# A change to a kernel

A Trainium2 kernel in Tile. Each change is traced through the code before it is run; then its result is given, and at the end why.

## The inputs

From the reference program:

~~~python
D_MODEL = 1024
BATCH = 1
SEQ = 2048
DEPTH = 2
HEAD_DIM = 64
N_HEADS = D_MODEL // HEAD_DIM
MEM_LEN = 256
MEM_HEADS = 4
SB_HEADS = (N_HEADS - MEM_HEADS) // 2
DIFF_HEADS = (N_HEADS - MEM_HEADS) // 2
DIFF_QK_DIM = HEAD_DIM // 2
DIFF_V_DIM = 2 * DIFF_QK_DIM
SWA_Q_HEADS = N_HEADS - MEM_HEADS
SWA_KV_HEADS = SWA_Q_HEADS // 4
SWA_GROUP = SWA_Q_HEADS // SWA_KV_HEADS
WINDOW = 128
BLOCK = 128
ROPE_THETA = 500000.0
ROPE_FRACTION = 4
MIX_WIDTH = N_HEADS * HEAD_DIM
DEEPNORM_ALPHA = (2 * DEPTH) ** 0.25
DEEPNORM_BETA = (8 * DEPTH) ** -0.25
LN_EPS = 1e-5
NEG_BIG = -1e30
N_EVEN = (DEPTH + 1) // 2
N_ODD = DEPTH // 2
EVEN_WIDTHS = (SB_HEADS * HEAD_DIM, SB_HEADS * HEAD_DIM, SB_HEADS * HEAD_DIM,
               DIFF_HEADS * 2 * DIFF_QK_DIM, DIFF_HEADS * 2 * DIFF_QK_DIM, DIFF_HEADS * DIFF_V_DIM,
               MEM_HEADS * HEAD_DIM, MIX_WIDTH)
EVEN_VALUE_SLOTS = (2, 5)
ODD_VALUE_SLOTS = (2,)
EVEN_IN = sum(EVEN_WIDTHS)
ODD_IN = sum(ODD_WIDTHS)
def setup_inputs(seed: int = 0) -> dict:
    key = jax.random.key(seed)
    ks = jax.random.split(key, 16)
    def nrm(k, shape, std):
        return std * jax.random.normal(k, shape, jnp.float32)
    fan = D_MODEL ** -0.5
    x = nrm(ks[0], (BATCH, SEQ, D_MODEL), 1.0)
    mem = nrm(ks[1], (BATCH, MEM_LEN, D_MODEL), 1.0)
    offsets = jax.random.randint(ks[2], (BATCH, 1), 0, 4096, dtype=jnp.int32)
    positions = offsets + jnp.arange(SEQ, dtype=jnp.int32)[None, :]
    memkv_scale = jnp.concatenate([jnp.ones((MEM_HEADS * HEAD_DIM,), jnp.float32),
                                   jnp.full((MEM_HEADS * HEAD_DIM,), DEEPNORM_BETA, jnp.float32)])
    out_std = MIX_WIDTH ** -0.5 * DEEPNORM_BETA
    return {
        'x': x,
        'mem': mem,
        'positions': positions,
        'w_in_even': nrm(ks[3], (N_EVEN, D_MODEL, EVEN_IN), fan) * _col_scale(EVEN_WIDTHS, EVEN_VALUE_SLOTS),
        'w_memkv_even': nrm(ks[4], (N_EVEN, D_MODEL, 2 * MEM_HEADS * HEAD_DIM), fan) * memkv_scale,
        'diff_lambda_even': nrm(ks[5], (N_EVEN, 4, DIFF_QK_DIM), 0.1),
        'diff_subln_even': 1.0 + nrm(ks[6], (N_EVEN, DIFF_V_DIM), 0.02),
        'w_out_even': nrm(ks[7], (N_EVEN, MIX_WIDTH, D_MODEL), out_std),
        'ln_g_even': 1.0 + nrm(ks[8], (N_EVEN, D_MODEL), 0.02),
        'ln_b_even': nrm(ks[9], (N_EVEN, D_MODEL), 0.02),
        'w_in_odd': nrm(ks[10], (N_ODD, D_MODEL, ODD_IN), fan) * _col_scale(ODD_WIDTHS, ODD_VALUE_SLOTS),
        'w_memkv_odd': nrm(ks[11], (N_ODD, D_MODEL, 2 * MEM_HEADS * HEAD_DIM), fan) * memkv_scale,
        'sinks_odd': nrm(ks[12], (N_ODD, SWA_Q_HEADS), 0.5),
        'w_out_odd': nrm(ks[13], (N_ODD, MIX_WIDTH, D_MODEL), out_std),
        'ln_g_odd': 1.0 + nrm(ks[14], (N_ODD, D_MODEL), 0.02),
        'ln_b_odd': nrm(ks[15], (N_ODD, D_MODEL), 0.02),
    }
def setup_inputs(seed=0):
    import zlib
    import numpy as np
    out = dict(_drawn_inputs(seed))
    spreads = {}
    factors = {'mem': 7.758,
     'w_memkv_even': 8.0,
     'diff_lambda_even': 8.0,
     'diff_subln_even': 8.0,
     'ln_g_even': 3.0,
     'ln_b_even': 2.848,
     'w_memkv_odd': 8.0,
     'sinks_odd': 64.0,
     'w_out_odd': 3.693,
     'ln_g_odd': 8.247,
     'ln_b_odd': 8.228}
    for name, (base, spread) in spreads.items():
        noise = np.random.default_rng([zlib.crc32(name.encode()), seed]).standard_normal(out[name].shape)
        drawn = base * np.exp(spread * noise) if base else spread * noise
        out[name] = jnp.asarray(drawn.astype(out[name].dtype))
    for name, factor in factors.items():
        out[name] = (out[name] * factor).astype(out[name].dtype)
    return out
~~~

## The kernel

This version passes the check below. Parts that the changes do not touch are left out, as marked.

~~~python
import math
from contextlib import ExitStack, contextmanager
import concourse.bass as bass
import concourse.tile as tile
from concourse import mybir
F32 = mybir.dt.float32
F32R = mybir.dt.float32r
BF16 = mybir.dt.bfloat16
I32 = mybir.dt.int32
AF = mybir.ActivationFunctionType
ALU = mybir.AluOpType
AX = mybir.AxisListType
S = 2048
D = 1024
P = 128
NB = S // P
TC = 512
NT = S // TC
NEG = -1e30
# ... lines 20 to 53 left out
class Net:
    def __init__(self, ctx, tc, ins, out):
# ... lines 56 to 59 left out
        self.sb = ctx.enter_context(tc.tile_pool(name="sb", bufs=1))
# ... lines 61 to 64 left out
    def nm(self, base):
        self.n += 1
        return f"{base}_{self.n}"
    @contextmanager
    def phase(self, bufs, banks, side="left"):
        with ExitStack() as ctx:
            layer = {k: (n, ctx.enter_context(self.tc.tile_pool(name=self.nm("p" + k), bufs=1, side=side, reuse_waits="tile")))
                     for k, n in bufs.items()}
            if banks:
                ps = ctx.enter_context(self.tc.tile_pool(name=self.nm("pp"), bufs=1, space=bass.MemoryType.PSUM, reuse_waits="tile"))
                layer.update({"ps" + k: (n, ps) for k, n in banks.items()})
            self.layers.append(layer)
            yield
            self.layers.remove(layer)
    def pool(self, tag):
        return next((layer[tag] for layer in reversed(self.layers) if tag in layer), None)
    def t(self, tag, dt=F32, shape=None):
        width = {"big": 2048, "wo": 1024, "row": 2176, "ex": 2048, "w": 1024, "rx": 1024, "gb": 1024, "kv": 2048}.get(tag, 512)
        n, pool = self.pool(tag)
        return pool.tile([P, width] if shape is None else shape, dt, tag=tag, bufs=n, name=self.nm(tag))
    def psum(self, tag, shape=None):
        n, pool = self.pool("ps" + tag)
        return pool.tile([P, 512] if shape is None else shape, F32, tag=tag, bufs=n, name=self.nm("ps" + tag))
    def tiny(self, w=8, dt=F32, tag="tiny", bufs=12):
        return self.sb.tile([P, w], dt, tag=tag, bufs=bufs, name=self.nm(tag))
# ... lines 90 to 93 left out
        k = self.turns.get(key, 0)
        self.turns[key] = k + 1
        return pattern[k % len(pattern)]
    def evac(self, out, in_, pattern="AV"):
        if self.turn(pattern, pattern) == "A":
            self.nc.scalar.copy(out, in_)
        else:
            self.nc.vector.tensor_copy(out, in_)
    def consts(self):
        nc, sb = self.nc, self.sb
        self.ident = sb.tile([P, P], F32, name="ident")
# ... lines 105 to 114 stand in the diff
        nc.vector.memset(self.halfpi, math.pi / 2)
        self.zero = sb.tile([P, 1], F32, name="zero")
        nc.vector.memset(self.zero, 0.0)
        self.mhalf = sb.tile([P, 8], F32, name="mhalf")
        nc.vector.memset(self.mhalf, -0.5)
        dl = self.t("c2")
        self.dma(dl[:, :128], self.i["dl"].partition_broadcast(P))
        pr = self.t("c2")[:, :64]
        dlv = dl[:, :128].rearrange("p (a b c) -> p a b c", a=2, b=2)
        nc.vector.tensor_mul(pr.rearrange("p (a c) -> p a c", a=2), dlv[:, :, 0, :], dlv[:, :, 1, :])
        sm = self.tiny(2)
# ... lines 126 to 128 left out
        self.nlam = sb.tile([P, 1], F32, name="nlam")
        nc.vector.tensor_sub(self.nlam, ex[:, 1:2], ex[:, 0:1])
        nc.vector.tensor_scalar_add(self.nlam, self.nlam, -LAMBDA_INIT)
        self.subg = sb.tile([P, 1], F32, name="subg")
# ... lines 133 to 136 left out
        self.nsink = sb.tile([P, 12], F32, name="nsink")
        self.dma(self.nsink, self.i["sinks"].partition_broadcast(P))
        nc.vector.tensor_scalar_mul(self.nsink, self.nsink, -1.0)
    def load_mask(self, k, place):
        t = self.t("c2")
        self.dma(t[:, :P], self.i["consts"][k])
        self.nc.vector.tensor_copy(self.mask[:, place * P:place * P + P], t[:, :P])
    def rope_tables(self, k, sink):
        nc = self.nc
        for t in range(NT):
            posi = self.t("c2", I32)
            self.dma(posi, self.i["pos"][t * TC:(t + 1) * TC].partition_broadcast(P))
            ang = self.t("c2")
            nc.vector.tensor_copy(ang, posi)
            nc.vector.tensor_scalar_mul(ang, ang, self.freq[:, k:k + 1])
            n = self.t("c2")
            nc.vector.tensor_scalar(n, ang, 1.0 / TWO_PI, MAGIC, ALU.mult, ALU.add)
            nc.vector.tensor_scalar_add(n, n, -MAGIC)
            for c in (C1, C2, C3):
                nc.vector.scalar_tensor_tensor(ang, n, -c, ang, ALU.mult, ALU.add)
# ... lines 157 to 164 left out
    def wtile_steps(self, src, n, eng):
        nc = self.nc
        raw = self.t("raw" if self.pool("raw") else "w", F32, [P, 1024])
        hi, lo = self.t("w", F32R), self.t("w", F32R)
        def fill(k):
            sl = slice(k * 1024 // n, (k + 1) * 1024 // n)
            self.dma(raw[:, sl], src[:, sl])
            nc.scalar.copy(hi[:, sl], raw[:, sl])
            eng.tensor_sub(lo[:, sl], raw[:, sl], hi[:, sl].bitcast(F32))
        return (tuple(x.rearrange("p (c f) -> p c f", c=8) for x in (hi, lo)), [lambda k=k: fill(k) for k in range(n)])
    def split(self, raw, tag):
        nc = self.nc
        hi, lo = self.t(tag, F32R), self.t(tag, F32R)
        nc.scalar.copy(hi, raw)
        nc.vector.tensor_sub(lo, raw, hi.bitcast(F32))
        return hi, lo
    def load_x(self, between):
        nc = self.nc
        self.xs = []
        for t in range(NT):
            row = []
            for h in range(2):
# ... lines 187 to 189 left out
                for c in range(0, 2048, n):
                    raw = self.t("w")[:, :n]
                    self.dma(raw, self.i["xT"][t, h, :, c:c + n])
                    nc.scalar.copy(hi[:, c:c + n], raw)
# ... lines 194 to 196 left out
                row.append((hi, lo))
            self.xs.append(row)
    def xpart(self, t, c, k, sl=slice(0, 512)):
        v = self.xs[t][c // 4][k].rearrange("p (c t) -> p c t", c=4)
        return v[:, c % 4, sl]
    def proj_t(self, w, t):
        return self.proj_side([w], t)[0]
    def proj_side(self, ws, t):
        out = [self.psum("mm") for _ in ws]
        for c in range(8):
            for ps, w in zip(out, ws):
                for k, (a, b) in enumerate(((0, 0), (0, 1), (1, 0))):
                    self.nc.tensor.matmul(ps, w[a][:, c, :], self.xpart(t, c, b), start=(c == k == 0), stop=(c == 7 and k == 2))
        return out
    def spill_parts(self, ps, dst, t, scale=None):
        nc = self.nc
        hi = self.t("c2", F32R)
        lo = self.t("c2", F32R)
        if scale is None:
            nc.scalar.copy(hi, ps)
            nc.vector.tensor_sub(lo, ps, hi.bitcast(F32))
        else:
            nc.scalar.mul(hi, ps, scale)
            nc.vector.scalar_tensor_tensor(lo, ps, scale, hi.bitcast(F32), ALU.mult, ALU.subtract)
        self.dma(dst[0, :, t * TC:(t + 1) * TC], hi)
        self.dma(dst[1, :, t * TC:(t + 1) * TC], lo)
    def rope(self, ps, cs, sn, shuf, t):
        nc = self.nc
        sl = slice(t * TC, (t + 1) * TC)
        q = self.t("c2")
        nc.scalar.copy(q, ps)
        sw = self.t("c2")
        nc.vector.stream_shuffle(sw, q, shuf)
        nc.gpsimd.tensor_mul(q, q, cs[:, sl])
        nc.vector.tensor_mul(sw, sw, sn[:, sl])
        nc.vector.tensor_add(q, q, sw)
        return q
    def layer1_proj(self):
# ... lines 235 to 268 left out
        for k, dst in enumerate((0, 1, self.sbq[1], self.sbk[1], self.sbq[2], self.sbk[2])):
            w = nxt
            for t in range(NT):
                ps = self.proj_t(w, t)
                if k < 2:
                    q = self.t("c2")
                    nc.scalar.mul(q, ps, 0.125)
                    for hh in range(2):
                        qs = self.t("c2", F32R)
# ... lines 278 to 294 left out
        for _ in side:
            pass
        self.nc = plain
        self.ropes = [[self.t("w") for _ in range(2)] for _ in range(2)]
# ... lines 299 to 302 left out
        for p in range(3):
            for base, dst in ((9, self.dfq), (12, self.dfk)):
                w = nxt
                for t in range(NT):
# ... lines 307 to 309 left out
                    hi = self.t("c2", F32R)
                    lo = self.t("c2", F32R)
                    nc.scalar.copy(hi, r)
# ... lines 313 to 317 left out
        for k, _ in enumerate(gates):
# ... lines 319 to 321 left out
    def rope_all(self):
        nc = self.nc
        def sink(dst):
            def store(t, ab, ang):
                nc.scalar.activation(ang, ang, AF.Sin)
                nc.scalar.activation(ab, ab, AF.Sin, bias=self.halfpi, scale=-1.0)
# ... lines 328 to 332 left out
    def vtile(self, g):
        wv = []
        for c in range(0, 8, 4):
            raw, hi, lo = self.t("w", F32, [P, 4, 256]), self.t("w", F32R, [P, 4, 256]), self.t("w", F32R, [P, 4, 256])
            self.dma(raw, self.i["wv"][g, :, c:c + 4, :])
            self.nc.scalar.copy(hi, raw)
            self.nc.gpsimd.tensor_sub(lo, raw, hi.bitcast(F32))
            wv.append((hi, lo))
        return wv
    def values(self, g, ws, side):
        nc = self.nc
        wv = ws[0]
        for b in range(NB):
            ps = self.psum("mm")
            k = 0
            for c in range(8):
                for x_, w_ in ((0, 0), (0, 1), (1, 0)):
                    lhs = self.xpart(b // 4, c, x_, slice((b % 4) * P, (b % 4 + 1) * P))
                    nc.tensor.matmul(ps[:, :256], lhs, wv[c // 4][w_][:, c % 4, :], start=(k == 0), stop=(k == 23))
                    k += 1
            v = self.t("c2")
# ... lines 354 to 359 left out
    def dup_parts(self, hi, lo, src, hh):
        nc = self.nc
        me, ot = slice(64 * hh, 64 * hh + 64), slice(64 - 64 * hh, 128 - 64 * hh)
        nc.scalar.copy(hi[me], src[me])
        nc.vector.tensor_sub(lo[me], src[me], hi[me].bitcast(F32))
        nc.scalar.copy(hi[ot], hi[me].bitcast(F32))
        nc.vector.tensor_copy(lo[ot], lo[me].bitcast(F32))
    def load_mem(self):
        mem = [self.t("w", F32, [P, 4, 256]) for _ in range(2)]
# ... lines 369 to 371 left out
    def memkv(self, W, mem, keep):
# ... lines 373 to 380 left out
        for f in range(4):
            yield
            w, nxt = nxt, load(f + 1) if f < 3 else None
            if f < 2:
                ps = self.psum("mm")
# ... lines 386 to 388 left out
                for hh in range(2):
                    h_ = m[:, hh] if keep else self.t("c2", F32R, [P, 2, 256])
# ... lines 391 to 393 left out
                mk.append(m)
            else:
                for b in range(2):
                    ps = self.psum("mm")
# ... lines 398 to 404 left out
    def tblocks(self, blocks, pattern="AV"):
        ps = self.psum("tp")
        n = len(blocks)
        for j, b in enumerate(blocks):
            self.nc.tensor.transpose(ps[:, j * P:(j + 1) * P], b, self.ident)
        o = self.t("wT" if self.pool("wT") else "c2")
        self.evac(o[:, :n * P], ps[:, :n * P], pattern)
        return o
    def softmax_pair(self, z, e, n0, sink=False):
        nc = self.nc
        nmx = self.tiny(2)
        nc.vector.reduce_max(nmx, z[:, :, n0:], axis=AX.X, negate=True)
        s = self.tiny(2)
        for hh in range(2):
            nc.scalar.activation(e[:, hh, n0:], z[:, hh, n0:], AF.Exp, bias=nmx[:, hh:hh + 1], accum_out=s[:, hh:hh + 1])
        r = self.tiny(2)
        nc.vector.reciprocal(r, s)
        if sink:
            nc.vector.memset(e[:, :, n0], 0.0)
        for hh in range(2):
            nc.vector.tensor_scalar_mul(e[:, hh, n0:], e[:, hh, n0:], r[:, hh:hh + 1])
    def mem_scores(self, qs, qcol, mk):
        z = self.psum("z", [P, 2, 256])
        for hh in range(2):
            for k in range(2):
                self.nc.tensor.matmul(z[:, hh, :], qs[:, hh, qcol], mk[:, hh, k, :], start=(k == 0), stop=(k == 1))
        e = self.t("e" if self.pool("e") else "c2", F32, [P, 2, 256])
# ... lines 432 to 435 left out
    def mem_values(self, wT, qcol, mv, pv):
        for b in range(2):
            for hh in range(2):
                self.nc.tensor.matmul(pv[64 * hh:64 * hh + 64, qcol], mv[:, b, 64 * hh:64 * hh + 64],
                                      wT[:, (2 * hh + b) * P:(2 * hh + b + 1) * P], start=(b == 0), stop=(b == 1))
    def mem_qb(self, qs, qcol, mk, mv, pv):
        self.mem_values(self.mem_turn(self.mem_scores(qs, qcol, mk)), qcol, mv, pv)
# ... lines 443 to 450 left out
    def load_sb(self, p):
        tag = "kd" if p == 1 else "kv"
        ks = [self.t(tag, F32R, [P, S]) for _ in range(2)]
        n = S if p else TC
        for lo in range(S - n, -1, -n):
# ... lines 456 to 461 left out
    def stick_breaking(self):
# ... lines 463 to 465 left out
        units = [(p, t, qi, c) for p, t in chunks for qi in range(3, -1, -1) for c in range(t, -1, -1)]
        kv, qs, sls, prs, zs, ws, wTs, pvs = {0: self.sb_first[:2]}, {(0, NT - 1): self.sb_first[2]}, {}, {}, {}, {}, {}, {}
        def begin(p, t):
# ... lines 469 to 474 left out
            if p == 2 and t == FT:
                self.fill = self.filler()
                steps.extend(next(self.fill))
                for f in steps[:4]:
                    f()
                del steps[:4]
# ... lines 481 to 484 left out
        def bounds(u):
            p, t, qi, c = u
            n = (4 * t + qi + 1) * P
            return n, c * 512, min(n, c * 512 + 512)
        def scores(u):
            p, t, qi, c = u
            n, lo, hi = bounds(u)
            m, diag, s0 = hi - lo, hi == n, int(lo == 0)
            if qi == 3 and c == t:
                begin(p, t)
            if c == t:
                prs[p, t, qi] = [self.t("row", F32, [P, 2048]) for _ in range(2)]
                for hh in range(2):
                    nc.gpsimd.memset(prs[p, t, qi][hh][:, n - 1:n], 1.0)
            z = self.psum("z", [P, 2, 512])
            for hh in range(2):
                for k in range(2):
# ... lines 502 to 508 stand in the diff
            n, lo, hi = bounds(u)
            m, s0, z = hi - lo, int(lo == 0), zs.pop(u)
            rest = self.t("s", F32, [P, 2, 512])
            self.nc.scalar.activation(rest[:, :, :m], z[:, :, :m], AF.Sigmoid, scale=-0.125)
            w = ws[u] = self.t("wb", F32, [P, 2, 512])
            self.nc.scalar.activation(w[:, :, :m], z[:, :, :m], AF.Sigmoid, scale=0.125)
            for hh in range(2):
                prr = prs[p, t, qi][hh]
                self.nc.vector.tensor_tensor_scan(
                    prr[:, lo + s0 - 1:hi - 1][:, ::-1], rest[:, hh, s0:m][:, ::-1], zero.to_broadcast([P, m - s0]),
                    prr[:, hi - 1:hi], ALU.mult, ALU.add)
# ... lines 520 to 524 left out
        def values(u):
            p, t, qi, c = u
            n, lo, hi = bounds(u)
            if qi == 3 and c == t:
                pvs[p, t] = self.psum("pv")
            pv, wT, nj = pvs[p, t], wTs.pop(u), (hi - lo) // P
            for j in range(nj):
                for hh in range(2):
                    self.nc.tensor.matmul(pv[64 * hh:64 * hh + 64, qi * P:(qi + 1) * P], kv[p][1][:, 4 * c + j, 64 * hh:64 * hh + 64],
                                          wT[hh][:, j * P:(j + 1) * P], start=(hi == n and j == 0), stop=(c == 0 and j == nj - 1))
            if qi == 0 and c == 0:
                mt = self.t("c2")
                self.nc.vector.tensor_mul(mt, pvs.pop((p, t)), sls.pop((p, t)))
                self.dma(self.m1[p, :, t * TC:(t + 1) * TC], mt, nc.scalar if p == 2 and t == 0 else None)
        done, steps = 0, []
        zero = self.psum("zero")[:, :1]
        nc.vector.memset(zero, 0.0)
# ... lines 542 to 544 left out
        for k, u in enumerate(units):
# ... lines 546 to 549 left out
                weights(units[k + SB_AHEAD])
            if u[0] == 2 and k > len(units) - 11:
                for f in steps[:1]:
                    f()
                del steps[:1]
            while k - done >= SB_GROUP or k == len(units) - 1 and done <= k:
                for v in units[done:done + SB_GROUP]:
                    values(v)
                done += SB_GROUP
        self.nc = nc
    def differential(self):
# ... lines 561 to 567 stand in the diff
        total = len(fill)
        beats = 0
        def mixed(a, b):
            order = sorted([((i + 0.5) / len(a), 0, i) for i in range(len(a))] + [((i + 0.5) / len(b), 1, i) for i in range(len(b))])
            return [(a, b)[k][i] for _, k, i in order]
        def take(steps, k):
            for f in steps[:k]:
                f()
            del steps[:k]
        for c in range(NT):
            self.load_dv(0, c)
        for s in range(-2, len(units)):
            scores, new = self.diff_scores(units[s + 2], rows) if s + 2 < len(units) else ([[]] * 4, [])
            mix = self.diff_mix(units[s + 1], rows) if 0 <= s + 1 < len(units) else [[]] * 4
            turns = self.diff_values(units[s], rows, tail) if 0 <= s else []
            for b in range(4):
                work = [f for c, (both, _) in enumerate(turns) if max(0, c - 1) == b for f in both]
# ... lines 585 to 593 stand in the diff
                work = mixed(work, fill[:n])
                del fill[:n]
                steps = mixed(scores[b], mix[b])
                if len(scores[b]) == 5 and mix[b]:
                    steps = scores[b][:2] + mix[b][:1] + scores[b][2:3] + mix[b][1:2] + scores[b][3:4] + mix[b][2:] + scores[b][4:]
                late = b == 0 and 0 < s + 2 < len(units) and units[s + 2][1:] == (0, 0)
                for f in (work + steps if late else mixed(steps, work)):
                    f()
                exps += new[2 * b:2 * b + 2]
                for groups in tail:
                    if groups:
                        for f in groups.pop(0):
# ... lines 606 to 613 stand in the diff
        for g in range(4):
            self.dma(k_[32 * g:32 * g + 32], self.dfk[p][g // 2, :, c * 512:c * 512 + 512].rearrange("(h r) t -> r h t", h=4))
        self.dk[p, c] = k_
    def load_dv(self, p, c):
        v = self.t("vc", F32, [P, 4, P])
        self.dma(v, self.v1[4 * c:4 * c + 4, :, 384 + p * P:384 + (p + 1) * P].rearrange("b k f -> k b f"))
        self.dv[p, c] = v
    def load_dq(self, p, k, h):
        for w in range(2):
            qs = self.t("qd" if h else "qa", F32R, [P, 4, 256])
            lo = (k if w else 3 - k) * TC + 256 * (h if w else 1 - h)
# ... lines 625 to 627 left out
    def diff_parts(self, unit):
        p, k, j = unit
        hi = 4 * (3 - k) + 3 - j
        return ((hi, 3 - k, 3 - j, (hi + 1) * P, 0), (4 * k + j, k, j, (4 * k + j + 1) * P, (hi + 1) * P))
    def diff_scores(self, unit, rows):
        p, k, j = unit
        scale = 32 ** -0.5
        parts = self.diff_parts(unit)
        def begin():
            if j == 0:
                self.dsum[p, k] = self.tiny(16, tag="s0", bufs=2)
            rows[unit] = [], self.tiny(4)
# ... lines 640 to 644 left out
        def chunk(hc, w, c):
            nc = self.nc
            qb, t, qi, n, col = parts[w]
            nch = (n + 511) // 512
            if c == 0 and w == 0:
                if hc == 0:
                    begin()
                rows[unit][0].append((self.t("row"), self.tiny(8, tag="mn", bufs=8)))
            e, mn = rows[unit][0][hc]
            mn = mn[:, 4 * w:4 * w + 4]
            lo, hi = c * 512, min(n, c * 512 + 512)
            m = hi - lo
            z = self.psum("z")
            diag = hi == n
# ... lines 659 to 670 stand in the diff
            if diag and w and hc == 3 and j == 3 and p < 2:
                for c in ((3, 2, 1) if k == 0 else (0,)):
                    self.load_dk(p + 1, c)
        def exps(hc, w):
            qb, t, qi, n, col = parts[w]
            e, mn = rows[unit][0][hc]
            s0, s1 = self.dsum[p, k], rows[unit][1]
            a = 8 * w + 2 * qi + hc // 2
            acc = s1[:, hc // 2 * 2 + w:hc // 2 * 2 + w + 1] if hc % 2 else s0[:, a:a + 1]
            self.nc.scalar.activation(e[:, col:col + n], e[:, col:col + n], AF.Exp, bias=mn[:, 4 * w + (w and n > 512):4 * w + (w and n > 512) + 1], scale=-1.0, accum_out=acc)
        order = [(w, c) for w in range(2) for c in range((parts[w][3] + 511) // 512)]
        return ([[lambda hc=hc, w=w, c=c: chunk(hc, w, c) for w, c in order] for hc in range(4)],
                [lambda hc=hc, w=w: exps(hc, w) for hc in range(4) for w in range(2)])
    def diff_mix(self, unit, rows):
        p, k, j = unit
        parts = self.diff_parts(unit)
        cf = {}
        def inverse(hh):
            cf[hh] = self.tiny(2)
            self.nc.vector.reciprocal(cf[hh], rows[unit][1][:, 2 * hh:2 * hh + 2])
        def factor(hh):
            i0, i1 = 2 * parts[0][2] + hh, 8 + 2 * parts[1][2] + hh
            self.nc.vector.scalar_tensor_tensor(cf[hh], self.dsum[p, k][:, i0:i1 + 1:i1 - i0], self.nlam, cf[hh], ALU.mult, ALU.mult)
        def mix(hh):
            x, y = rows[unit][0][2 * hh][0], rows[unit][0][2 * hh + 1][0]
            n = parts[0][3]
            for w, (lo, hi) in ((1, (n, 17 * P)), (0, (0, n // 2)), (0, (n // 2, n))):
                def piece(lo=lo, hi=hi, w=w):
                    self.nc.vector.scalar_tensor_tensor(x[:, lo:hi], y[:, lo:hi], cf[hh][:, w:w + 1], x[:, lo:hi], ALU.mult, ALU.add)
                late[hh].append(piece)
            late[hh].pop(0)()
        def take(hh, k):
            for f in late[hh][:k]:
                f()
            del late[hh][:k]
        late = [], []
        i0, f0, m0 = lambda: inverse(0), lambda: factor(0), lambda: mix(0)
        i1, f1, m1 = lambda: inverse(1), lambda: factor(1), lambda: mix(1)
        return [[i0, f0, m0, lambda: take(0, 1)], [lambda: take(0, 1), i1, f1, m1], [lambda: take(1, 1)], [lambda: take(1, 1)]]
    def diff_values(self, unit, rows, tail):
        p, k, j = unit
        parts = self.diff_parts(unit)
        def turn(w, c, hh, wT):
            qb, t, qi, n, col = parts[w]
            if j == 0 and c == 0 and hh == 0:
                self.dsl[p, t] = self.load_silu(self.silu[3 + p], t)
            lo, hi = col + c * 512, col + min(n, c * 512 + 512)
            wT.append(self.tblocks([rows[unit][0][2 * hh][0][:, b:b + P] for b in range(lo, hi, P)], EVAC_C))
# ... lines 719 to 733 stand in the diff
        out = []
        for w in (1, 0):
            for c in range((parts[w][3] + 511) // 512):
                wT = []
# ... lines 738 to 746 stand in the diff
            for j in range(4):
                self.nc.tensor.transpose(x["tp"][:, j * P:(j + 1) * P], uT[:, j * P:(j + 1) * P], self.ident)
        def copy():
            x["u"] = self.t("c2")
            self.nc.scalar.copy(x["u"], x.pop("tp"))
        def square():
            x["sq"] = self.t("c2")
            self.nc.scalar.activation(x["sq"], x["u"], AF.Square)
        def sums():
            v, t0 = self.tiny(8), self.tiny(8)
            self.nc.vector.reduce_sum(v, x["sq"].rearrange("p (h d) -> p h d", d=64), axis=AX.X)
            self.nc.vector.scalar_tensor_tensor(t0, s0, EPS, s0, ALU.mult, ALU.mult)
            self.nc.vector.scalar_tensor_tensor(v, v, 1.0 / 64, t0, ALU.mult, ALU.add)
            x["v"] = v
        def power():
            self.nc.gpsimd.tensor_tensor(x["v"], x["v"], self.mhalf, ALU.pow)
            u = x["u"].rearrange("p (h d) -> p h d", d=64)
            self.nc.gpsimd.tensor_mul(u, u, x["v"].unsqueeze(2).to_broadcast([P, 8, 64]))
        def back():
            x["tp"] = self.psum("tp")
            for j in range(4):
                self.nc.tensor.transpose(x["tp"][:, j * P:(j + 1) * P], x["u"][:, j * P:(j + 1) * P], self.ident)
        def scale():
            mt = self.t("c2")
            self.nc.vector.scalar_tensor_tensor(mt, x.pop("tp"), self.subg, self.dsl[p, t], ALU.mult, ALU.mult)
            self.dma(self.m1[3 + p, :, t * TC:(t + 1) * TC], mt)
        steps = turn, copy, square, sums, power, back, scale
        tail.append([[steps[k] for k in group] for group in GROUPS])
    def filler(self):
        i = self.i
        tiles = (0, 1, 2, 6, 7)
        wo, raws, parts, res = {}, {}, {}, {}
# ... lines 779 to 782 left out
        def wsplit(h, k):
            w = wo[h, k] = self.t("wo", F32R, [P, 2, 512])
            self.nc.scalar.copy(w[:, 0, :], raws[k])
            (self.nc.vector if h else self.nc.gpsimd).tensor_sub(w[:, 1, :], raws[k], w[:, 0, :].bitcast(F32))
        def load(f):
            if f < len(blocks):
# ... lines 789 to 792 left out
                parts[f] = m
# ... lines 794 to 797 left out
        def split(f):
            if f < len(blocks):
                m = parts[f]
                mh, ml = self.t("mp", F32R, [P, 5, P]), self.t("mp", F32R, [P, 5, P])
                self.nc.scalar.copy(mh, m)
                self.nc.gpsimd.tensor_sub(ml, m, mh.bitcast(F32))
                parts[f] = mh, ml
        def products(f, c):
            if c == 0:
                res["ps"] = self.psum("mm")
            for k, (a, b) in enumerate(((0, 0), (0, 1), (1, 0))):
                self.nc.tensor.matmul(res["ps"], parts[f][a][:, c, :], wo[blocks[f][0], c][:, b, :], start=(c == 0 and k == 0), stop=(c == 4 and k == 2))
        def finish(f):
            h, tb = blocks[f]
            self.nc.vector.scalar_tensor_tensor(res[f], res[f], ALPHA, res["ps"], ALU.mult, ALU.add)
# ... lines 813 to 826 left out
    def memory(self, mk, mv):
# ... lines 828 to 833 left out
        e, wT, pv = {}, {}, {}
        cols = [slice(qi * P, (qi + 1) * P) for qi in range(4)]
        for u in range(34):
            if u > 1:
                k, qi = (u - 2) // 4, (u - 2) % 4
                f, t = chunks[k]
                if qi == 0:
                    pv[k] = self.psum("pv")
                self.mem_values(wT[u - 2], cols[qi], mv[:, :, f * P:(f + 1) * P], pv[k])
                if qi == 3:
                    o = self.t("c2")
                    self.evac(o, pv[k])
                    self.dma(self.om[f, :, t * TC:(t + 1) * TC], o)
            if 0 < u < 33:
                wT[u - 1] = self.mem_turn(e[u - 1])
            if u < 32:
                k, qi = u // 4, u % 4
                if qi == 1 and k < 7:
                    load(k + 1)
                e[u] = self.mem_scores(got[k], cols[qi], mk[chunks[k][0]])
            yield
    def load_wo(self, wsrc, tiles, raws, pattern, copy):
        w = []
        for c in tiles:
# ... lines 858 to 860 left out
            copy(wt[:, 0, :], raw)
            eng = self.nc.gpsimd if self.turn("wo", pattern) == "P" else self.nc.vector
            eng.tensor_sub(wt[:, 1, :], raw, wt[:, 0, :].bitcast(F32))
            w.append(wt)
        return w
    def out_mm(self, mp, w, hs):
        ps = self.psum("mm")
# ... lines 868 to 873 left out
    def out_proj(self, w, msrc, spans, res, alpha, lng, lnb, tbs, ahead):
# ... lines 875 to 891 left out
        for k, tb in enumerate(tbs):
# ... lines 893 to 896 left out
            self.nc.scalar.copy(mh, m)
            nc.gpsimd.tensor_sub(ml, m, mh.bitcast(F32))
            st = self.tiny(12, tag="st", bufs=2)
            for h in range(2):
# ... lines 901 to 904 left out
                else:
                    nc.vector.scalar_tensor_tensor(r[:, hs], r[:, hs], alpha, ps, ALU.mult, ALU.add)
# ... lines 907 to 912 left out
            nc.vector.scalar_tensor_tensor(r, r, mvr[:, 0:1], g, ALU.subtract, ALU.mult)
            if alpha:
                for hs in (slice(0, 512), slice(512, 1024)):
                    nc.vector.scalar_tensor_tensor(r[:, hs], r[:, hs], rs, b[:, hs], ALU.mult, ALU.add)
# ... lines 917 to 921 left out
    def join(self, tail):
# ... lines 923 to 932 left out
        def turn(tb, r):
            self.dma(self.x2[tb], r)
            t, q = tb // 4, tb % 4
            sl = slice(q * P, (q + 1) * P)
            for h in range(2):
                ps = self.psum("tp")
# ... lines 939 to 941 left out
                if t == last:
                    if h not in raws:
                        raws[h] = self.t("ex")
                    nc.scalar.copy(raws[h].rearrange("p (c t) -> p c t", c=4)[:, :, sl], view[0])
                else:
                    if (t, h) not in xs:
                        xs[t, h] = self.t("big", F32R), self.t("big", F32R)
                    hi, lo = (x.rearrange("p (c t) -> p c t", c=4)[:, :, sl] for x in xs[t, h])
                    nc.scalar.copy(hi, view[0])
# ... lines 951 to 954 left out
        for k in range(NB):
            ready.append(next(blocks))
            for f in plan.get(k, ()):
                if tail[f]:
                    tail[f]()
# ... lines 960 to 975 left out
        for _ in gates:
            pass
        self.nc = nc
    def qstack_head(self, qs, src, hh, eng):
        me, ot = slice(64 * hh, 64 * hh + 64), slice(64 - 64 * hh, 128 - 64 * hh)
        self.nc.scalar.copy(qs[me], src[me])
# ... lines 982 to 984 left out
        for hh in range(2):
            self.qstack_head(qs[:, hh, :], src, hh, eng)
        return qs
    def rope2_chunk(self, ps, cs, scale, n=P, eng=None):
        nc = self.nc
        eng = eng or nc.gpsimd
        q = self.t("c2")
        nc.scalar.mul(q[:n], ps[:n], scale)
        sw = self.t("c2")
# ... lines 994 to 998 left out
    def load_silu(self, src, t):
        sl = self.t("sl")
        self.dma(sl, src[:, t * TC:(t + 1) * TC])
        return sl
    def swa_scores(self, qb, head, qs, qcol, ks):
        nc = self.nc
        n0 = P if qb == 0 else 0
        ns = P - 1 if qb == 0 else 0
        z = self.psum("z", [P, 2, 256])
        lo = n0 + qb % 4 * P
        for hh in range(2):
            for k in range(2):
                nc.tensor.matmul(z[:, hh, n0:], qs[:, hh, qcol], ks[:, k, lo:lo + 256 - n0], start=(k == 0), stop=(k == 1))
# ... lines 1012 to 1018 stand in the diff
            nc.scalar.activation(e[:, hh, ns:], e[:, hh, ns:], AF.Exp, bias=nmx[:, hh:hh + 1], scale=-1.0, accum_out=s[:, hh:hh + 1])
        nc.vector.reciprocal(r, s)
        nc.vector.memset(e[:, :, ns], 0.0)
        for hh in range(2):
            if hh:
                nc.scalar.mul(e[:, hh, ns:], e[:, hh, ns:], r[:, hh:hh + 1])
            else:
                nc.vector.tensor_scalar_mul(e[:, hh, ns:], e[:, hh, ns:], r[:, hh:hh + 1])
        return e
    def swa_turn(self, qb, e):
        return self.tblocks([e[:, hh, b * P:(b + 1) * P] for hh in range(2) for b in range(qb == 0, 2)], "AAV")
    def swa_values(self, qb, wT, qcol, vg, pv):
        nb = 2 - (qb == 0)
        for i in range(nb):
            blk = qb - nb + 1 + i
            for hh in range(2):
                j = hh * nb + i
                self.nc.tensor.matmul(pv[64 * hh:64 * hh + 64, qcol], vg[blk // 4][:, blk % 4, :], wT[:, j * P:(j + 1) * P],
                                      start=(i == 0), stop=(i == nb - 1))
    def gates(self, W, dst, om=None, m1=None, order=None, ws=None):
# ... lines 1039 to 1042 left out
        def load(k):
            if om is not None and k < len(order) and order[k][0] >= 6:
                f, t = order[k]
                done[f, t] = self.t("c2")
                self.dma(done[f, t], om[f - 6, :, t * TC:(t + 1) * TC])
        for k, (f, t) in enumerate(order):
            if f not in ws:
                ws[f] = self.wtile(W[f])
            sl = slice(t * TC, (t + 1) * TC)
            load(k + AHEAD)
            ps = self.proj_t(ws[f], t)
            sg = self.t("c2")
            nc.scalar.activation(sg, ps, AF.Sigmoid)
            nc.vector.tensor_mul(sg, ps, sg)
            if (f, t) in done:
                nc.vector.tensor_mul(sg, sg, done.pop((f, t)))
                self.dma(m1[f, :, sl], sg)
            else:
                self.dma(dst[f][:, sl], sg)
            yield
    def layer2_kv(self):
# ... lines 1064 to 1067 left out
        def values(g, t, vt):
            tp = self.psum("tp")
            for j in range(4):
                self.nc.tensor.transpose(tp[:, j * 64:(j + 1) * 64], vt[:64, j * P:(j + 1) * P], self.ident[:64, :64])
            v = self.t("c2")
            nc.vector.tensor_copy(v[:, :256], tp[:, :256])
# ... lines 1074 to 1076 left out
        for t in range(NT):
            sl = slice(t * TC, (t + 1) * TC)
            cs = self.t("cs", F32, [P, 2, 512])
            self.dma(cs[:64], self.rope2[:, :64, sl].rearrange("k p t -> p k t"))
            for g in range(3):
                ps = self.proj_t(ws[g], t)
                vt = self.t("c2")
                nc.vector.tensor_copy(vt[:64], ps[64:])
                r = self.rope2_chunk(ps, cs, 1.0, 64)
                hi = self.t("c2", F32R)
                nc.scalar.copy(hi[:64], r[:64])
                nc.vector.tensor_sub(r[:64].bitcast(F32R), r[:64], hi[:64].bitcast(F32))
                self.dma(self.k2[g][:, 0, sl], hi[:64])
                self.dma(self.k2[g][:, 1, sl], r[:64])
# ... lines 1091 to 1095 left out
    def layer2(self):
# ... lines 1097 to 1105 left out
        def queries(i):
            f, t = order[i]
            got = {}
            def part(n):
                if n == 0:
                    got["ps"] = self.psum("mm")
                w = weights(f)
                for c in (2 * n, 2 * n + 1):
                    for k, (a, b) in enumerate(((0, 0), (0, 1), (1, 0))):
                        self.nc.tensor.matmul(got["ps"], w[a][:, c, :], self.xpart(t, c, b), start=(c == 0 and k == 0),
                                              stop=(c == 7 and k == 2))
                if n == 3:
# ... lines 1118 to 1120 left out
                    else:
                        q = self.t("c2")
# ... lines 1123 to 1128 left out
                    if i == 29:
                        raws = [x[:, 1024 * h:1024 * h + 1024] for x in (self.t("big"), self.t("big")) for h in range(2)]
                        out.extend(self.load_wo(self.i["wouto"], range(8), raws * 2, "P", nc.scalar.copy))
            return [lambda n=n: part(n) for n in range(4)]
        def gate(i):
            t = order[i][1]
            got = {}
            def part(n):
                if n == 0:
                    got["ps"] = self.psum("mm")
                for c in (2 * n, 2 * n + 1):
                    for k, (a, b) in enumerate(((0, 0), (0, 1), (1, 0))):
                        self.nc.tensor.matmul(got["ps"], wts[8][a][:, c, :], self.xpart(t, c, b), start=(c == 0 and k == 0),
                                              stop=(c == 7 and k == 2))
                if n == 3:
                    sls[i] = self.t("sl")
# ... lines 1145 to 1173 left out
        cols = [slice(qi * P, (qi + 1) * P) for qi in range(4)]
        fill = [(4 * (i - 1) + n - 5, f) for i in range(2, 32) for n, f in enumerate(queries(i))]
        fill += [(122 + n, f) for n, f in enumerate(gate(30) + gate(31))]
# ... lines 1177 to 1182 left out
        for u in range(128 + 5):
            if u < 128:
                i, qi = u // 4, u % 4
                f, t = order[i]
                if f < 6:
                    es[u] = self.swa_scores(4 * t + qi, 2 * f, qss[i], cols[qi], ks[f, t])
                else:
                    es[u] = self.mem_scores(qss[i], cols[qi], ks[f])
# ... lines 1191 to 1196 left out
            if u >= 5:
                i, qi = (u - 5) // 4, (u - 5) % 4
                f, t = order[i]
                if qi == 0:
                    pvs[i] = self.psum("pv")
                if f < 6:
                    v = {t_: vs.get((f, t_)) for t_ in (t - 1, t)}
                    self.swa_values(4 * t + qi, wTs.pop(u - 5), cols[qi], v, pvs[i])
                else:
                    self.mem_values(wTs.pop(u - 5), cols[qi], vs[f], pvs[i])
                if qi == 3:
                    mt = sls.pop(i)
                    nc.vector.tensor_mul(mt, pvs.pop(i), mt)
                    self.dma(self.m2[f, :, t * TC:(t + 1) * TC], mt, nc.scalar if i > 29 else None)
            if 3 <= u < 128 + 3:
                f, t = order[(u - 3) // 4]
                wTs[u - 3] = self.swa_turn(4 * t + (u - 3) % 4, es.pop(u - 3)) if f < 6 else self.mem_turn(es.pop(u - 3))
            if u % 4 == 3 and u < 124:
                load_v(u // 4 + 1)
        self.nc = nc
# ... lines 1217 to 1223 stand in the diff
                with self.phase({"big": 8, "w": 13, "c2": 9, "mv": 2}, {"mm": 3, "z": 2, "tp": 2, "pv": 1}):
# ... lines 1225 to 1237 stand in the diff
            with self.phase({"big": 16}, {}):
                with self.phase({"w": 4, "raw": 1}, {"mm": 5, "tp": 3}):
                    with self.phase({"ex": 1, "m": 2, "mp": 4, "rx": 5, "gb": 2}, {}):
                        self.join(tail)
                    with self.phase({"w": 6, "cs": 2, "c2": 7}, {}):
                        self.layer2_kv()
                        for _ in self.gates(i["wo"][11:19], self.silu2, order=[(f, t) for f in range(2, 7) for t in range(NT)] + [(7, 3), (7, 0)]):
# ... lines 1245 to 1251 stand in the diff
                    self.nc = PinnedCore(nc, self.tc, ("tensor",))
                    for tb, r in self.out_proj(w, self.m2, ((0, 8),), self.x2, ALPHA, i["ln_go"], i["ln_bo"], tbs, 3):
                        n = D // 2 if tb == tbs[-1] else D
                        for c in range(0, D, n):
                            self.dma(self.out[tb][:, c:c + n], r[:, c:c + n], nc.scalar if c else None)
def build(tc, ins, out):
    with ExitStack() as ctx:
        net = Net(ctx, tc, ins, out)
        net.run()
    return net
def layout(inputs):
# ... lines 1263 to 1272 left out
    consts = np.stack([np.eye(P), np.where(k > q, 0.0, NEG), np.where(k <= q, 0.0, NEG)]).astype(np.float32)
    freq = np.zeros((P, 2), np.float32)
    for col, per, half in ((0, 32, 4), (1, 64, 8)):
        f = np.exp(-(np.arange(half, dtype=np.float32) / np.float32(half)) * np.float32(math.log(500000.0)))
        for r in range(P):
            if r % per < 2 * half:
                freq[r, col] = -f[r % per] if r % per < half else f[r % per - half]
# ... lines 1280 to 1314 left out
~~~

## The check

Each version is built for the chip and then run in the instruction-level simulator with its race detector on. The run must end, and the outputs must be finite and agree with the reference within bounds. A version can fail by a data race, a semaphore race, a deadlock, NaN or inf, wrong values, a read of memory that it has not written, or a refusal by the build. The simulator fills memory that was never written with NaN and refuses most reads of bytes that still belong to an earlier tile. Tile gives a tile its slot at its first write; tiles of one tag take their slots in the order in which the code first writes them, while other ready work may be reordered; a deadlock over slots is found when the kernel is built. The race detector takes semaphore waits and drains, with what follows from them, as order. Queue order serves between TensorE's matmuls and transposes, except in the row-tile case below; on another engine it does not order a compute instruction's write after an earlier compute instruction's read, whatever the distance. It also counts as data races, when nothing orders them, two engines on one PSUM bank and 32-partition quadrant, reads included; two matmuls from different row tiles of one tiling mode into one bank and quadrant; and two Pool instructions in which different Q7 cores both read or both write the same 16 partitions, the cores being counted from each operand's start partition. A wait on an engine's compute instruction covers its earlier compute instructions. Most reads of SBUF or PSUM bytes last written under another tensor's name are refused, padding included.

## Change 1, to the kernel above

~~~diff
--- before.py
+++ after.py
@@ -105,10 +105,10 @@
         self.dma(self.ident, self.i["consts"][0])
         self.identb = sb.tile([P, P], BF16, name="identb")
         nc.vector.tensor_copy(self.identb, self.ident)
-        self.mask = sb.tile([P, 3 * P + 2], BF16, name="mask")
-        nc.vector.memset(self.mask[:, :2 * P], 0.0)
-        nc.vector.memset(self.mask[:, 3 * P:], NEG)
-        self.load_mask(2, 2)
+        self.mask = sb.tile([P, 4 * P + 2], BF16, name="mask")
+        nc.vector.memset(self.mask[:, :3 * P], 0.0)
+        nc.vector.memset(self.mask[:, 4 * P:], NEG)
+        self.load_mask(2, 3)
         self.freq = sb.tile([P, 2], F32, name="freq")
         self.dma(self.freq, self.i["freq"])
         self.halfpi = sb.tile([P, 1], F32, name="halfpi")
@@ -502,7 +502,7 @@
                     self.nc.tensor.matmul(z[:, hh, :m], qs[p, t][:, hh, k, qi * P:(qi + 1) * P], kv[p][0][hh][:, lo:hi], start=(k == 0),
                                           stop=(k == 1 and not diag))
                 if diag:
-                    self.nc.tensor.matmul(z[:, hh, m - P:m], self.identb, self.mask[:, 2 * P + 1:3 * P + 1], start=False, stop=True)
+                    self.nc.tensor.matmul(z[:, hh, m - P:m], self.identb, self.mask[:, 3 * P + 1:4 * P + 1], start=False, stop=True)
             zs[u] = z
         def weights(u):
             p, t, qi, c = u
@@ -561,7 +561,7 @@
         nc = self.nc
         self.nc = PinnedCore(nc, self.tc, ("tensor", "scalar"))
         units = [(p, k, j) for p in range(3) for k in range(2) for j in range(4)]
-        self.dv, self.dsl, self.dsum, self.dpv = {}, {}, {}, {}
+        self.dv, self.dsl, self.dsum, self.dpv, self.duT = {}, {}, {}, {}, {}
         rows = {}
         exps, pend, tail = [], [], []
         fill = [f for steps in self.fill for f in steps]
@@ -585,9 +585,10 @@
                 if turns:
                     pend += [f for c in PRODUCTS[b] for f in turns[c][1]]
                 if pend:
-                    work.append(lambda fs=pend: take(fs, len(fs)))
+                    work.insert(len(work) if b else 0, lambda fs=pend: take(fs, len(fs)))
                 pend = turns[4][1] if turns and b == 3 else []
-                work[2:2] = exps[:2]
+                at = 2 if b else 3
+                work[at:at] = exps[:2]
                 del exps[:2]
                 beats += HEAD if s < 0 else 1
                 n = max(0, int(total * beats / (4 * (len(units) + 2 * HEAD) * FILL)) - total + len(fill))
@@ -606,8 +607,11 @@
                             f()
         take(pend, 9)
         take(fill, len(fill))
+        tail = [[f for group in groups for f in group] for groups in tail]
+        for steps in tail[-2:]:
+            take(steps, 2)
         self.nc = nc
-        tail = [f for groups in tail for group in groups for f in group]
+        tail = [None if k < 2 else f for steps in tail[-2:] for k, f in enumerate([None] * (7 - len(steps)) + steps)]
         return [None] * (14 - len(tail)) + tail
     def load_dk(self, p, c):
         k_ = self.t(("kc", "kc", "kc", "kd", "kd", "kd", "kc", "kc", "kd", "kc", "kd", "kc")[len(self.dk)], F32R, [P, 4, 512])
@@ -659,12 +663,11 @@
             q = self.dq[p, k, j // 2, w][:, hc, (qi % 2) * P:(qi % 2 + 1) * P]
             nc.tensor.matmul(z[:, :m], q, self.dk[p, c][:, hc, :m], start=True, stop=True)
             before = mn[:, :1] if w and c else 3e38
-            acc, n0 = mn[:, c:c + 1], max(0, m - 3 * P) if diag else m
-            if n0:
-                nc.vector.tensor_scalar(e[:, col + lo:col + lo + n0], z[:, :n0], -scale, before, ALU.mult, ALU.min, accum_out=acc)
+            acc = mn[:, c:c + 1]
             if diag:
-                nc.vector.tensor_tensor_reduce(e[:, col + lo + n0:col + hi], z[:, n0:m], self.mask[:, 3 * P + n0 - m:3 * P], -scale,
-                                               acc if n0 else before, ALU.add, ALU.min, acc)
+                nc.vector.tensor_tensor_reduce(e[:, col + lo:col + hi], z[:, :m], self.mask[:, 4 * P - m:4 * P], -scale, before, ALU.add, ALU.min, acc)
+            else:
+                nc.vector.tensor_scalar(e[:, col + lo:col + hi], z, -scale, before, ALU.mult, ALU.min, accum_out=acc)
             if w and c == 0:
                 first, k_ = rows[unit][0][hc][1], (parts[0][3] + 511) // 512
                 nc.vector.tensor_reduce(first[:, :1], first[:, :k_], AX.X, ALU.min)
@@ -719,15 +722,23 @@
         def product(w, c, half, wT):
             qb, t, qi, n, col = parts[w]
             nch = (n + 511) // 512
-            if j == 0 and c == 0 and half == 0:
-                self.dpv[p, t] = self.psum("pv")
-            pv = self.dpv[p, t]
+            if w == 1 and c == 0 and half == 0:
+                self.dpv[unit] = self.psum("pv", [P, 2, P])
+            pv = self.dpv[unit][:, w, :]
             for i in range(2 * half, min(2 * half + 2, qb + 1 - 4 * c)):
                 for hh in range(2):
-                    self.nc.tensor.matmul(pv[64 * hh:64 * hh + 64, qi * P:(qi + 1) * P], self.dv[p, c][:, i, 64 * hh:64 * hh + 64],
+                    self.nc.tensor.matmul(pv[64 * hh:64 * hh + 64, :], self.dv[p, c][:, i, 64 * hh:64 * hh + 64],
                                           wT[hh][:, i * P:(i + 1) * P], start=(c == 0 and i == 0), stop=(4 * c + i == qb))
+            if c == nch - 1 and half:
+                if j == 0:
+                    self.duT[p, t] = self.t("uT")
+                if w == 0:
+                    for w_, (_, t_, qi_, _, _) in enumerate(parts):
+                        self.nc.scalar.copy(self.duT[p, t_][:, qi_ * P:(qi_ + 1) * P], self.dpv[unit][:, w_, :])
+                    if j == 3:
+                        for w_ in (1, 0):
+                            self.diff_norm(p, parts[w_][1], self.dsum[p, k][:, 8 * w_:8 * w_ + 8], self.duT[p, parts[w_][1]], tail)
             if j == 3 and c == nch - 1 and half:
-                self.diff_norm(p, t, self.dsum[p, k][:, 8 * w:8 * w + 8], pv, tail)
                 if w == 0 and p < 2:
                     for c in ((3,) if k == 0 else (0, 1, 2)):
                         self.load_dv(p + 1, c)
@@ -738,9 +749,7 @@
                 out.append(([lambda w=w, c=c, hh=hh, wT=wT: turn(w, c, hh, wT) for hh in range(2)],
                             [lambda w=w, c=c, half=half, wT=wT: product(w, c, half, wT) for half in range(2)]))
         return out
-    def diff_norm(self, p, t, s0, pv, tail):
-        uT = self.t("c2")
-        self.nc.scalar.copy(uT, pv)
+    def diff_norm(self, p, t, s0, uT, tail):
         x = {}
         def turn():
             x["tp"] = self.psum("tp")
@@ -1012,7 +1021,7 @@
         e = self.t("e", F32, [P, 2, 256])
         nmx, s, r = self.tiny(2), self.tiny(2), self.tiny(2)
         for hh in range(2):
-            nc.vector.tensor_tensor_reduce(e[:, hh, n0:], z[:, hh, n0:], self.mask[:, P + n0:3 * P], -1.0, self.nsink[:, head + hh:head + hh + 1],
+            nc.vector.tensor_tensor_reduce(e[:, hh, n0:], z[:, hh, n0:], self.mask[:, 2 * P + n0:4 * P], -1.0, self.nsink[:, head + hh:head + hh + 1],
                                            ALU.add, ALU.min, nmx[:, hh:hh + 1])
         nc.vector.tensor_copy(e[:, :, ns], self.nsink[:, head:head + 2])
         for hh in range(2):
@@ -1217,7 +1226,7 @@
         return out
     def run(self):
         nc, dr, i = self.nc, self.dr, self.i
-        with self.phase({"c2": 3, "sl": 2}, {}):
+        with self.phase({"c2": 4, "sl": 2}, {}):
             keys = ExitStack()
             keys.enter_context(self.phase({"kd": 3}, {}))
             with self.phase({"kv": 3, "qs": 2}, {}):
@@ -1225,13 +1234,13 @@
                     self.layer1_proj()
                 right = ExitStack()
                 right.enter_context(self.phase({"rx": 3, "mp": 5, "wo": 5, "kc": 3, "qa": 2}, {}, "right"))
-                with self.phase({"row": 4, "wb": 4, "s": 3, "wT": 7}, {"z": 2, "tp": 2, "pv": 1, "zero": 1}, "right"):
+                with self.phase({"row": 4, "wb": 4, "s": 3, "wT": 6}, {"z": 2, "tp": 2, "pv": 1, "zero": 1}, "right"):
                     self.stick_breaking()
             self.rp = dr.tile([NB, P, D], F32, name="rp")
             self.silu2 = [dr.tile([P, S], F32, name=f"silu2_{f}") for f in range(8)]
             self.m2 = dr.tile([8, P, S], F32, name="m2")
-            with self.phase({"qd": 2, "wT": 7, "vc": 4, "row": 9},
-                            {"mm": 1, "z": 3, "tp": 2, "pv": 2}):
+            with self.phase({"qd": 2, "wT": 7, "vc": 4, "row": 9, "uT": 2},
+                            {"mm": 1, "z": 4, "tp": 2, "pv": 1}):
                 tail = self.differential()
             keys.close()
             right.close()
@@ -1245,7 +1254,7 @@
                             pass
                 with self.phase({"w": 4, "raw": 1, "cs": 2, "e": 4, "wT": 4, "kc": 2, "qs": 2, "vg": 4},
                                 {"mm": 2, "z": 3, "tp": 2, "pv": 1}):
-                    self.load_mask(1, 1)
+                    self.load_mask(1, 2)
                     w = self.layer2()
                 with self.phase({"gb": 2, "m": 3, "mp": 5, "rx": 6}, {"mm": 8}):
                     tbs = [4 * t + q for t in (3, 0, 1, 2) for q in range(3, -1, -1)]
~~~

### Trace

**Step 1. The diff in order.**
- consts: `mask` grows to 4P+2 columns. Zeros fill [:3P], the diagonal mask sits at place 3, and NEG fills the last 2 columns.
- scores: the mask slice moves to 3P+1:4P+1.
- differential: a new dict `duT`; at b == 0 `take` goes to index 0 of `work` and exps to index 3. The tail is flattened, and two steps of its last two entries run early.
- chunk: one `tensor_tensor_reduce` covers the whole diagonal chunk.
- product: one PSUM tile [P, 2, P] per unit, copied to `uT`. `diff_norm` is called for both halves together and loses its own copy.
- swa: slice 2P+n0:4P, with `load_mask(1, 2)`.
- pools: c2 3→4, wT 7→6 (stick breaking), uT 2 new, z 3→4, pv 2→1.

**Step 2. Mask columns.** In bf16, 0:384 are zero, 384:512 the triangle, 512:514 NEG. Stick breaking reads 385:513, 128 columns: the triangle shifted by one plus a NEG column, as 257:385 gave before. Differential reads 512-m:512. For m=128 that is 384:512; for m=512 it is 0:512, with 384 zeros first. All of it is written in consts. In layer 2, place 2 is 256:384, and swa reads 256:512 (n0=0) or 384:512 (n0=128), matching z widths 256 and 128. The layout is consistent.

**Step 3. The merged score op.** Is `before` legal in it? The removed line passed either `acc` or `before` in that place, so both the [P,1] and constant forms were used. Only z is in PSUM. A non-diagonal chunk has m=512, so bare `z` fits 512 output columns. With w=1 and c=1 (k=1, n 640 to 1024), the chunk is always diagonal, and the start value is mn[:, :1], written by c=0. With w=0 it is 3e38, and `acc` is written, not read first. Masked entries become about +1.8e29, and exp at scale -1 gives 0. Values agree.

**Step 4. Two groups in one pv bank.** `self.psum("pv", [P, 2, P])` uses 1 KiB of one bank. Banks: 1+4+2+1 = 8. The PSUM page says a start clears the bits of the whole bank in its quadrants, leaving data. Unit (0,0,0): w=1, qb=0, turn 0, one matmul per hh with start and stop. Then w=0, qb=15, turns 1 to 4, 16 matmuls per hh. Unit (0,1,0): w=1, qb=4, turns 0 and 1; w=0, qb=11, turns 2 to 4. With products in turn order, w=1 has stopped before w=0 starts, so the lost bits do not matter. hh=0 and hh=1 lie in different quadrants. PRODUCTS is not printed, but turn 4 always goes last through `pend`.

**Step 5. Release of the single pv slot.** The copies stand in the half=1 call of the last w=0 chunk. When qb%4 < 2 that half has no matmul, yet the call still runs. Every column of both halves was written. Unit N's last product is first in beat 0 of the next trip, and unit N+1's products follow it in list order. The pinned scalar copies thus precede the next tensor write to pv in program order, so no wait points backwards.

**Step 6. `work.insert(... 0 ...)`.** `pend` at b=0 holds turn 4 of the previous unit plus PRODUCTS[0]. Would a turn-0 product now precede its own transposes, with `wT[hh]` on an empty list? That happens only if PRODUCTS[0] is not empty, and its definition is left out. Exps at index 3 land after take and two turns, the same place among the turns as before. At s=0 pend is empty, and index 3 merely shifts exps by one turn. For s<0 the slice appends. The printed lines show no failure.

**Step 7. uT.** At j=0 the w=1 call makes duT[p,t1], and the w=0 call makes duT[p,t0] before the copies. w=0 fills qi=3,2,1,0 and w=1 fills 0,1,2,3, so all 512 columns are written when j=3 calls `diff_norm`. The next pair's first copy comes a unit later than the `diff_norm` call, and two slots suffice if the first group holds `turn`. The sums still take 8*w_ to 8*w_+8 of dsum.

**Step 8. Two norms in lockstep.** Both entries now pop groups on the same beat; earlier they were several beats apart. c2 may hold uA, uB, sqA and sqB: four, which the pool now has. For tp there are two slots. If GROUPS separated `turn` from `copy`, both slots would be held while later `tblocks` ask for one, and a scalar evacuation ahead of `copy` would close a cycle. GROUPS is not printed. For `back` and `scale`, the reader is on the unpinned vector engine, so the slot is freed. sl: a waiting silu load does not block `scale`, which needs only its own older tile.

**Step 9. End of differential.** `take(pend, 9)` runs the last products, so the last two entries have seven steps each. `take(steps, 2)` runs turn and copy for each, which reads uT while its pool is open. u lives in outer c2. The list becomes [None, None, 5 steps] twice, length 14, keeping every step's index. Earlier entries have had about 16 beats and are finished. The plan in `join` is not printed; the first norm's steps 2 to 6 may now fall to it.

**Step 10. wT 6 in stick breaking.** Each unit takes two wT tiles and `values` consumes both. Where units are transposed whole, the number held under pinned tensor order is even. The earlier seven slots sufficed, so the need was at most six. The loop lines that call the transposes are left out.

**Step 11. Space.** Stick breaking, bytes: c2 8192, sl 4096, kd 24576, kv 24576, qs 16384, mp 12800, wo 20480, kc 24576, qa 8192, row 32768, wb 16384, s 12288, wT 12288, sum 217600, plus rx. With rx at 4096 each the sum is 229888, over 229376, and the passing version had the same sum. So rx tiles there must be narrower, as `res[f]` added to a 512-column `ps` suggests: 3*2048 gives 223744. The net growth is the mask's 256 bytes. Differential: left 150016, right 72192 with that rx, sum 222208, below the stick-breaking phase. Small constants of about 3 KiB fit beside both.

**Step 12. Weighing.** No certain fault shows in printed lines. Open points, in the order met, are PRODUCTS[0], GROUPS against two tp slots, and the join plan. The c2 growth and the two early steps fit the lockstep design. The riskiest new access is the scalar read of both pv halves after the second start in that bank. It is closed by `for w in (1, 0)`, which ends w=1's group first, and by `start=(c == 0 and i == 0)`, which clears bits and not data. The forecast is a pass, with a slot deadlock the main alternative.

Verdict before the run: it passes the check (chance of passing: 69 in 100).

### Result

The version passed the check. It also gave the right result on a Trainium2 chip.

## Why change 1 passed

A near version was refused by the build:

~~~text
ValueError: Not enough space for pool "pwT_846" with 14 kb per partition, max_allocated=0 in MemoryType.SB. There was 8.4375 kb per partition left
  Pool allocated at kernel.py:71
  line 1318, in kernel: build(tc, args, out)
  line 1264, in build: with ExitStack() as ctx:
~~~

From that version to this one:

~~~diff
--- before.py
+++ after.py
@@ -608,6 +608,9 @@
         take(pend, 9)
         take(fill, len(fill))
+        tail = [[f for group in groups for f in group] for groups in tail]
+        for steps in tail[-2:]:
+            take(steps, 2)
         self.nc = nc
-        tail = [f for groups in tail for group in groups for f in group]
+        tail = [None if k < 2 else f for steps in tail[-2:] for k, f in enumerate([None] * (7 - len(steps)) + steps)]
         return [None] * (14 - len(tail)) + tail
     def load_dk(self, p, c):
@@ -1224,5 +1227,5 @@
     def run(self):
         nc, dr, i = self.nc, self.dr, self.i
-        with self.phase({"c2": 3, "sl": 2, "uT": 3}, {}):
+        with self.phase({"c2": 4, "sl": 2}, {}):
             keys = ExitStack()
             keys.enter_context(self.phase({"kd": 3}, {}))
@@ -1232,10 +1235,10 @@
                 right = ExitStack()
                 right.enter_context(self.phase({"rx": 3, "mp": 5, "wo": 5, "kc": 3, "qa": 2}, {}, "right"))
-                with self.phase({"row": 4, "wb": 4, "s": 3, "wT": 7}, {"z": 2, "tp": 2, "pv": 1, "zero": 1}, "right"):
+                with self.phase({"row": 4, "wb": 4, "s": 3, "wT": 6}, {"z": 2, "tp": 2, "pv": 1, "zero": 1}, "right"):
                     self.stick_breaking()
             self.rp = dr.tile([NB, P, D], F32, name="rp")
             self.silu2 = [dr.tile([P, S], F32, name=f"silu2_{f}") for f in range(8)]
             self.m2 = dr.tile([8, P, S], F32, name="m2")
-            with self.phase({"qd": 2, "wT": 7, "vc": 4, "row": 9},
+            with self.phase({"qd": 2, "wT": 7, "vc": 4, "row": 9, "uT": 2},
                             {"mm": 1, "z": 4, "tp": 2, "pv": 1}):
                 tail = self.differential()
~~~

The tightest place is SBUF in the stick-breaking phase. The near version kept `"uT": 3` in the outer phase, so 6 KiB stayed allocated there, beside `"c2": 3` and `"wT": 7`. The message asks 14 KiB for `pwT` and finds 8.4375. It does not name the phase; stick breaking is likely, because there `wT` is the last pool, while in the differential phase `vc` and `row` (84.5 KiB) still follow it.

This version drops the outer `uT` (minus 6 KiB) and adds one c2 (plus 2), so 12.4375 KiB remain before `wT`. `"wT": 6` takes 12 and leaves 0.4375. Seven would still not fit. The deciding rule comes from the message: a pool must fit in what is left per partition.

Moving `uT` into the differential phase ends its life before `join`. `take(steps, 2)` therefore runs `turn`, the last reader of `uT`, and `copy`, which moves its PSUM result into `x["u"]`, inside the phase, and the remaining steps start from `x["u"]` in the outer c2. The `None` entries keep the step indices.

The shared pv bank stays right because w=1 finishes before w=0 starts, and a start clears bits, not data (PSUM page).

The trace in hindsight. The forecast was right. Step 11 picked the critical phase and summed its large pools correctly: 217600 bytes, 223744 with narrow rx. Its "Small constants of about 3 KiB" was a guess; the message gives the margin, 0.4375 KiB after `wT`. With the trace's own limit of 229376 and its 223744 bytes of large pools, that margin leaves 5184 bytes (about 5.1 KiB) for everything else. Its limit of 229376 differs from the skill page's 208 KiB usable (212992 bytes), which 217600 already exceeds, yet the build accepted. The pass settles the doubts left on unprinted `PRODUCTS`, `GROUPS` and the join plan (steps 6, 8, 9). Step 10's "the need was at most six" rested on left-out lines; the pass shows six suffice. Steps 7 and 9 close the `uT` lifetime.

To carry over. When a pool moves between nested phases or its slot count changes, add up every phase that lies inside its lifetime, not only the one that uses it, and check that the last reader of its tiles runs before it closes.
